# A change to a kernel

A Trainium2 kernel in Tile. Each change is traced through the code before it is run; then its result is given, and at the end why.

## The inputs

From the reference program:

~~~python
D_MODEL = 1024
BATCH = 1
SEQ = 256
DEPTH = 2
GRID_W = 64
CTX_LEN = 256
NORM_EPS = 1e-6
ROPE_THETA = 10000.0
Q_BLOCK = 128
GDN_HEADS = 8
GDN_DK = 64
GDN_DV = 64
GDN_CONV = 5
GDN_CHUNK = 64
GDN_QK_W = GDN_HEADS * GDN_DK
GDN_V_W = GDN_HEADS * GDN_DV
MLA_HEADS = 8
MLA_NOPE = 64
MLA_ROPE = 32
MLA_V = 64
MLA_Q_LORA = 256
MLA_KV_LORA = 128
NA_HEADS = 8
NA_DIM = 64
NA_WIN_H = 8
NA_WIN_W = 16
NA_W = NA_HEADS * NA_DIM
GQA_HEADS = 8
GQA_KV_HEADS = 2
GQA_DIM = 64
D_FF = -(-(8 * D_MODEL) // (3 * 256)) * 256
EVEN_SPLITS = (2 * GDN_QK_W + GDN_V_W, GDN_V_W, 2 * GDN_HEADS, 2 * GDN_HEADS, MLA_Q_LORA, MLA_KV_LORA, MLA_ROPE)
ODD_SPLITS = (NA_W, NA_W, NA_W, GQA_HEADS * GQA_DIM, GQA_KV_HEADS * GQA_DIM, GQA_KV_HEADS * GQA_DIM)
IN_EVEN = sum(EVEN_SPLITS)
IN_ODD = sum(ODD_SPLITS)
MIX_EVEN = GDN_V_W + MLA_HEADS * MLA_V
MIX_ODD = NA_W + GQA_HEADS * GQA_DIM
N_EVEN = (DEPTH + 1) // 2
N_ODD = DEPTH // 2
HEAD_DIM = 64
ATTN_WIDTH = D_MODEL // 2
KV_HEADS = 2
def setup_inputs(seed=0):
    out = dict(first_inputs(seed))
    for name, value in second_inputs(seed + 1).items():
        if name != "x":
            out[name + "_2"] = value
    return out
def setup_inputs(seed=0):
    import zlib
    import numpy as np
    out = dict(_drawn_inputs(seed))
    spreads = {}
    factors = {'mla_q_norm': 4.703,
     'mla_kv_norm': 2.98,
     'na_rpb': 12.351,
     'gqa_q_norm': 4.458,
     'gqa_k_norm': 4.477,
     'conv_ln_b_2': 4.665,
     'gdn_out_norm': 2.921}
    for name, (base, spread) in spreads.items():
        noise = np.random.default_rng([zlib.crc32(name.encode()), seed]).standard_normal(out[name].shape)
        drawn = base * np.exp(spread * noise) if base else spread * noise
        out[name] = jnp.asarray(drawn.astype(out[name].dtype))
    for name, factor in factors.items():
        out[name] = (out[name] * factor).astype(out[name].dtype)
    return out
~~~

## The kernel

This version passes the check below. Parts that the changes do not touch are left out, as marked.

~~~python
import math
from contextlib import ExitStack
import numpy as np
import concourse.bass as bass
import concourse.tile as tile
from concourse import mybir
from concourse._compat import with_exitstack
F32 = mybir.dt.float32
FR = mybir.dt.float32r
BF = mybir.dt.bfloat16
I32 = mybir.dt.int32
AF = mybir.ActivationFunctionType
ALU = mybir.AluOpType
AX = mybir.AxisListType
PSUM = bass.MemoryType.PSUM
DRAM = bass.MemoryType.DRAM
D = 1024
S = 256
EPS = 1e-6
NEG = -1.0e30
def _consts():
    packs = {}
    def put(pack, name, a):
        a = np.asarray(a, np.float32).reshape(128, -1)
        packs.setdefault(pack, []).append((name, a))
# ... lines 26 to 43 left out
    def axial(rot):
        t = np.arange(S)
        n = rot // 4
        inv = (10000.0 ** (-(np.arange(n, dtype=np.float32)) / np.float32(n))).astype(np.float32)
        row = (t // 64).astype(np.float32)
        col = (t % 64).astype(np.float32)
        ang = np.concatenate([row[:, None] * inv, col[:, None] * inv], -1).astype(np.float32)
        cs, sn = np.cos(ang.astype(np.float64)), np.sin(ang.astype(np.float64))
        full = np.concatenate([cs, cs, -sn, sn], -1)
        return full.reshape(2, 128, 2 * rot).transpose(1, 0, 2)
# ... lines 54 to 79 left out
CONST, COFF = _consts()
class Ctx:
    pass
def load_const(K, pack, pool):
    t = sbt(K, [128, CONST[pack].shape[1]], F32, "const_" + pack, 1, pool)
    K.nc.gpsimd.dma_start(t, K.ins["const_" + pack])
    K.cst[pack] = t
def const(K, n):
    pack, a, b = COFF[n]
    return K.cst[pack][:, a:b]
def setup(K, tc, ctx, ins, out):
    K.nc = tc.nc
    K.tc = tc
    K.ins = ins
    K.out = out
    K.n = 0
    K.sb = ctx.enter_context(tc.tile_pool(name="sb", bufs=1))
    K.cur = K.sb
    K.dr = ctx.enter_context(tc.tile_pool(name="dr", bufs=1, space=DRAM))
    K.cst = {}
    K.open = []
    K.np = 2
    K.c = lambda n: const(K, n)
def nm(K, s="t"):
    K.n += 1
    return f"{s}{K.n}"
def sbt(K, shape, dt=F32, tag=None, bufs=1, pool=None):
    return (pool or K.sb).tile(shape, dt, name=nm(K, tag or "u"), tag=tag or nm(K, "one"), bufs=bufs)
def cut(K, shape, dt=F32, tag=None, bufs=1):
    return sbt(K, shape, dt, tag, bufs, K.cur)
class Pool:
    def __init__(self, K, name, side="left"):
        self.K, self.name, self.side = K, name, side
    def __enter__(self):
        K = self.K
        self.cm = K.tc.tile_pool(name=nm(K, self.name), bufs=1, reuse_waits="tile", side=self.side)
        p = self.cm.__enter__()
        self.old = K.cur
        K.cur = p
        return p
    def __exit__(self, *a):
        self.K.cur = self.old
        return self.cm.__exit__(*a)
def opened(K, name, side="left"):
    cm = K.tc.tile_pool(name=nm(K, name), bufs=1, reuse_waits="tile", side=side)
    p = cm.__enter__()
    K.open.append((p, cm))
    return p
def closed(K, p):
    for q, cm in K.open:
        if q is p:
            cm.__exit__(None, None, None)
class On:
    def __init__(self, K, pool):
        self.K, self.pool = K, pool
    def __enter__(self):
        self.old, self.K.cur = self.K.cur, self.pool
    def __exit__(self, *a):
        self.K.cur = self.old
class Banks:
    def __init__(self, K, kinds, alias=()):
        self.K, self.kinds, self.alias = K, kinds, dict(alias)
    def __enter__(self):
        K = self.K
        self.cm = K.tc.tile_pool(name=nm(K, "ps"), bufs=1, space=PSUM, reuse_waits="tile")
        K.ps = self.cm.__enter__()
        K.kinds, K.alias = self.kinds, self.alias
    def __exit__(self, *a):
        return self.cm.__exit__(*a)
def bank(K, kind):
    kind = K.alias.get(kind, kind)
    return K.ps.tile([128, 512], F32, name=nm(K, kind), tag=kind, bufs=K.kinds[kind])
def acc(K):
    return bank(K, "acc")
def aux(K):
    return bank(K, "aux")
KG = 2
class Weights:
    def __init__(self, K, pool, rb, hb, tag=""):
        self.K, self.tag = K, tag
        self.raws, self.parts, self.nr = [], [], 0
        self.pool = pool
        self.add(pool, rb, hb)
    def add(self, pool, rb, hb):
        self.raws.append((pool, rb))
        self.parts.append((pool, hb))
        self.order()
    def drop(self):
        self.raws.pop()
        self.parts.pop()
        self.order()
    def order(self):
        def spread(xs):
            at = [((i + 0.5) / n, j) for j, (_, n) in enumerate(xs) for i in range(n)]
            return [xs[j] for _, j in sorted(at)]
        self.ro, self.po = spread(self.raws), spread(self.parts)
    def tiles(self):
        K = self.K
        rp, rn = self.ro[self.nr % len(self.ro)]
        pp, pn = self.po[self.nr % len(self.po)]
        self.nr += 1
        return (sbt(K, [128, KG, 512], F32, "wraw", rn, rp), sbt(K, [128, KG, 512], FR, "whi" + self.tag, pn, pp),
                sbt(K, [128, KG, 512], FR, "wlo" + self.tag, pn, pp))
    def cut(self, raw, hi, lo, eng):
        self.K.nc.scalar.copy(hi, raw)
        (eng or self.K.nc.vector).tensor_tensor(lo, raw, hi.bitcast(F32), op=ALU.subtract)
    def load(self, w, kt0, nk, c0, wd, eng=None):
        raw, hi, lo = self.tiles()
        self.K.nc.sync.dma_start(raw[:, :nk, :wd],
                                 w[kt0 * 128:(kt0 + nk) * 128, c0:c0 + wd].rearrange("(k p) n -> p k n", p=128))
        self.cut(raw[:, :nk, :wd], hi[:, :nk, :wd], lo[:, :nk, :wd], eng)
        return hi, lo
    def load2(self, wa, wb, kt0, c0):
        raw, hi, lo = self.tiles()
        for i, w in enumerate((wa, wb)):
            self.K.nc.sync.dma_start(raw[:, :, i * 256:(i + 1) * 256],
                                     w[kt0 * 128:(kt0 + KG) * 128, c0:c0 + 256].rearrange("(k p) n -> p k n", p=128))
        self.cut(raw, hi, lo, None)
        return hi, lo
def split(K, hi, lo, src, hi_eng=None):
    nc = K.nc
    (hi_eng or nc.scalar.copy)(hi, src)
    nc.vector.tensor_tensor(lo, src, hi.bitcast(F32), op=ALU.subtract)
def newton(K, v, post=1.0, tag=""):
    nc = K.nc
# ... lines 205 to 216 left out
    return y
def rsqrt(K, ss, scale, eps, post=1.0, tag=""):
    p, n = ss.shape[0], ss.shape[-1]
    v = sbt(K, [128, 1 if n == 1 else 64], F32, "rsv%d" % (n == 1) + tag, 2)[:, :n][:p]
    K.nc.vector.tensor_scalar(v, ss, float(scale), float(eps), op0=ALU.mult, op1=ALU.add)
    return newton(K, v, post, tag)
def rstd2(K, ss, tag=""):
    v = sbt(K, [128, 1], F32, "rsv1" + tag, 2)
    K.nc.vector.tensor_scalar(v, ss[:, 0:1], ss[:, 1:2], D * EPS, op0=ALU.add, op1=ALU.add)
    return newton(K, v, math.sqrt(D), tag)
def mod_begin(K):
# ... lines 228 to 231 left out
    nc.scalar.activation(e, cc, AF.Tanh, scale=0.5)
# ... lines 233 to 240 left out
    K.grow = [[K.dr.tile([2, D], F32, name=f"grow{l}{i}") for i in range(2)] for l in range(2)]
    K.modc = [sbt(K, [128, 2, 48]) for l in range(2)]
def mod_chunk(K, W, pool, l, n, both=False):
    nc = K.nc
    ps = bank(K, "gv")
    row = sbt(K, [5, 512], F32, "mrow", 1, pool)
    nc.gpsimd.dma_start(row[4:5, :], K.ins["b_mod"][l, n * 512:(n + 1) * 512].unsqueeze(0))
    for g in range(0, 8, KG):
        hi, lo = W.load(K.ins["w_mod"][l], g, KG, n * 512, 512, nc.gpsimd if both and g % 4 else None)
        for k in range(KG):
            kt = g + k
            nc.tensor.matmul(ps[:4, :], K.cl[:, kt, :], hi[:, k, :], start=(kt == 0), stop=False)
            nc.tensor.matmul(ps[:4, :], K.cl[:, kt, :], lo[:, k, :], start=False, stop=(kt == 7))
    nc.scalar.copy(row[:4, :], ps[:4, :])
    sec, half = divmod(n, 2)
    sel = K.c("sel")[:5, :]
    ps = bank(K, "gv")
    if sec in (2, 5):
        i = sec // 3
# ... lines 260 to 268 left out
    dst = K.modc[l][:, :, f0:f0 + 4]
    src = ps[:, :8].rearrange("p (f s) -> p s f", s=2)
    if sec in (1, 4):
        gain = K.col("pre")[:, (l * 2 + sec // 3) * 8 + half * 4:(l * 2 + sec // 3) * 8 + half * 4 + 4]
        nc.vector.scalar_tensor_tensor(dst, src, 1.0, bc(gain, [128, 2, 4], 1), op0=ALU.add, op1=ALU.mult)
    else:
        nc.vector.tensor_copy(dst, src)
def gate_row(K, l, s, i):
    t = cut(K, [128, D])
    K.nc.gpsimd.dma_start(t, K.grow[l][i][s].partition_broadcast(128))
    return t
def coef_mod(K, l, i, s):
    m = K.modc[l]
    sh, sc = 24 * i, 24 * i + 8
    return lambda k: (m[:, s, sc + k:sc + k + 1], m[:, s, sh + k:sh + k + 1])
def rstd_of(K, h, junk, scale=1.0 / D, eps=EPS):
    nc = K.nc
    ss = sbt(K, [128, 1], F32, "ss", 8)
    nc.scalar.activation(junk, h, AF.Square, accum_out=ss)
    return rsqrt(K, ss, scale, eps)
def to_features(K, x, coef, hi, lo, t):
    nc = K.nc
    tk = slice(t * 128, (t + 1) * 128)
    for k4 in range(0, 8, 4):
        ps = aux(K)
        for k in range(4):
            nc.tensor.transpose(ps[:, k * 128:(k + 1) * 128], x[:, (k4 + k) * 128:(k4 + k + 1) * 128], K.ident)
        src = ps.rearrange("p (k t) -> p k t", k=4)
        if coef is not None:
            u = cut(K, [128, 4, 128], F32, "u32", 2)
            for k in range(4):
                a, b = coef(k4 + k)
                nc.scalar.activation(u[:, k, :], ps[:, k * 128:(k + 1) * 128], AF.Identity, scale=a, bias=b)
            src = u
        split(K, hi[:, k4:k4 + 4, tk], lo[:, k4:k4 + 4, tk], src)
def norm_tile(K, h, ss, coef, hi, lo, t, row=None):
    r = rstd2(K, ss, "n")
    x = cut(K, [128, D], F32, "xn", 2)
    for q in range(2):
        cs = slice(q * 512, q * 512 + 512)
        if row is not None:
            K.nc.vector.scalar_tensor_tensor(x[:, cs], h[:, cs], r, row[:, cs], op0=ALU.mult, op1=ALU.mult)
        else:
            K.nc.vector.tensor_scalar_mul(x[:, cs], h[:, cs], r)
    to_features(K, x, coef, hi, lo, t)
def squares(K, h, ss, q, tag="sqj"):
    j = cut(K, [128, 512], F32, tag, 1)
    K.nc.scalar.activation(j, h[:, q * 512:q * 512 + 512], AF.Square, accum_out=ss[:, q:q + 1])
def post_norm(K, G, hdst, after, sq=True, T=2):
    nc = K.nc
    ys, sss = {}, {}
    def consume(c, t, ps):
        if t not in ys:
            ys[t] = cut(K, [128, D], F32, "y", T)
            sss[t] = cut(K, [128, 2], F32, "yss", 4)
        y, ss = ys[t], sss[t]
        cs = slice(c * 512, c * 512 + 512)
        junk = cut(K, [128, 512], F32, "yj", 1)
        nc.scalar.activation(junk, ps, AF.Square, accum_out=ss[:, c:c + 1])
        nc.vector.tensor_tensor(y[:, cs], ps, G(t)[:, cs], op=ALU.mult)
        if c == 1:
            r = rstd2(K, ss, "p")
            s2 = cut(K, [128, 2], F32, "hss", 4)
            h = hdst(t)
            for q in range(2):
                cq = slice(q * 512, q * 512 + 512)
                nc.vector.scalar_tensor_tensor(h[:, cq], y[:, cq], r, h[:, cq], op0=ALU.mult, op1=ALU.add)
                if sq:
                    squares(K, h, s2, q)
            after(t, s2)
    return consume
def mm3(K, ps, ah, al, bh, bl, start, stop):
    mm = K.nc.tensor.matmul
    mm(ps, ah, bh, start=start, stop=False)
    mm(ps, ah, bl, start=False, stop=False)
    mm(ps, al, bh, start=False, stop=stop)
def kts(xh, xl, n=None):
    return [(xh[:, k, :], xl[:, k, :]) for k in range(n or xh.shape[1])]
def by_chunk(nc_, T):
    return [(c, t) for c in range(nc_) for t in range(T)]
def linear_tok(K, W, xs, w, chunks, order, consume, kord=None):
    KT = len(xs)
    kord = kord or list(range(KT))
    ws = {}
    for ci, t in order:
        c0, wd = chunks[ci]
        if ci not in ws:
            gs = sorted({kt // KG for kt in kord}, key=lambda g: min(kord.index(k) for k in range(g * KG, min(KT, g * KG + KG))))
            ws[ci] = {g: W.load(w, g * KG, min(KG, KT - g * KG), c0, wd) for g in gs}
        ps = acc(K)
        tk = slice(t * 128, (t + 1) * 128)
        for i, kt in enumerate(kord):
            wh, wl = ws[ci][kt // KG]
            mm3(K, ps[:, :wd], xs[kt][0][:, tk], xs[kt][1][:, tk], wh[:, kt % KG, :wd], wl[:, kt % KG, :wd],
                i == 0, i == KT - 1)
        consume(ci, t, ps)
def linear_feat(K, W, xh, xl, w, KT, c0, fts, T, consume):
    for i0 in range(0, len(fts), 4):
        nf = min(4, len(fts) - i0)
        f0 = fts[i0]
        ws = [W.load(w, g, min(KG, KT - g), c0 + f0 * 128, nf * 128) for g in range(0, KT, KG)]
        for f in range(nf):
            ps = acc(K)
            fs = slice(f * 128, (f + 1) * 128)
            for kt in range(KT):
                wh, wl = ws[kt // KG]
                mm3(K, ps[:, :T], wh[:, kt % KG, fs], wl[:, kt % KG, fs], xh[:, kt, :T], xl[:, kt, :T],
                    kt == 0, kt == KT - 1)
            consume(f0 + f, ps)
def linear_deep(K, W, src, w, KT, lags, consume):
    G = range(0, KT, KG)
    for c in range(2):
        pss = {t: acc(K) for t in range(len(lags))}
        held = {}
        lag = lags if c else [0] * len(lags)
        for i in range(len(G) + max(lag)):
            if i < len(G):
                nk = min(KG, KT - G[i])
                held[i] = W.load(w, G[i], nk, c * 512, 512) + src(G[i], nk)
            for t in range(len(lags)):
                j = i - lag[t]
                if not 0 <= j < len(G):
                    continue
                wh, wl, xh, xl = held[j]
                tk = slice(t * 128, (t + 1) * 128)
                nk = min(KG, KT - G[j])
                for k in range(nk):
                    mm3(K, pss[t], xh[:, k, tk], xl[:, k, tk], wh[:, k, :], wl[:, k, :],
                        G[j] + k == 0, G[j] + k == KT - 1)
                if j == len(G) - 1:
                    consume(c, t, pss[t])
def feat_split(K, hi, lo, ps, scale=1.0):
    if scale == 1.0:
        return split(K, hi, lo, ps)
    K.nc.scalar.mul(hi, ps, float(scale))
    K.nc.vector.scalar_tensor_tensor(lo, ps, float(scale), hi.bitcast(F32), op0=ALU.mult, op1=ALU.subtract)
def heads_T(K, src, hi, lo, T, scale=1.0):
    ps = aux(K)
    for t in range(T):
        K.nc.tensor.transpose(ps[:, t * 128:(t + 1) * 128], src(t), K.ident)
    feat_split(K, hi, lo, ps[:, :T * 128], scale)
def attend(K, pair, t, score, v, O, scale=1.0):
    nc = K.nc
    sm = cut(K, [128, 2], F32, "sm", 4)
    pts = []
    for hh in range(2):
        h = 2 * pair + hh
        ps, nmx = score(h, t, bank(K, "s"))
        n = ps.shape[-1]
        if nmx is None:
            nmx = cut(K, [128, 1], F32, "nmx", 6)
            nc.vector.tensor_reduce(nmx, ps, axis=AX.X, op=ALU.max, negate=True)
        if scale != 1.0:
            nc.vector.tensor_scalar_mul(nmx, nmx, float(scale))
        p = cut(K, [128, 512], F32, "p", K.np)
        nc.scalar.activation(p[:, :n], ps, AF.Exp, bias=nmx, scale=float(scale), accum_out=sm[:, hh:hh + 1])
        tp = bank(K, "tp")
        for j in range(n // 128):
            nc.tensor.transpose(tp[:, j * 128:(j + 1) * 128], p[:, j * 128:(j + 1) * 128], K.ident)
        pt = cut(K, [128, 512], F32, "pt", K.np)
        if hh:
            nc.vector.tensor_copy(pt[:, :n], tp[:, :n])
        else:
            nc.scalar.copy(pt[:, :n], tp[:, :n])
        pts.append((pt, n // 128))
    po = bank(K, "po")
    for hh in range(2):
        pt, nj = pts[hh]
# ... lines 437 to 441 left out
    nc.vector.tensor_tensor(O.rearrange("p (h d) -> p h d", h=2), po[:, :128].rearrange("p (h d) -> p h d", h=2),
                            bc(r, [128, 2, 64], 2), op=ALU.mult)
def out_features(K, O, hi, lo, k0, t):
    n = O.shape[-1] // 128
    ps = aux(K)
    for k in range(n):
        K.nc.tensor.transpose(ps[:, k * 128:(k + 1) * 128], O[:, k * 128:(k + 1) * 128], K.ident)
    tk = slice(t * 128, (t + 1) * 128)
    split(K, hi[:, k0:k0 + n, tk], lo[:, k0:k0 + n, tk], ps[:, :n * 128].rearrange("p (k t) -> p k t", k=n))
def bc(ap, shape, axis):
    return ap.unsqueeze(axis).to_broadcast(shape)
def l0_inproj_small(K, W):
    ws = [W.load(K.ins["w_in_even"], g, KG, 2048, 448) for g in range(0, 8, KG)]
    pss = [bank(K, k) for k in ("g", "g", "g", "po")]
    for kt in range(8):
        wh, wl = ws[kt // KG]
        for t in range(4):
            tk = slice(t * 128, (t + 1) * 128)
            mm3(K, pss[t][:, :448], K.uh[:, kt, tk], K.ul[:, kt, tk], wh[:, kt % KG, :448], wl[:, kt % KG, :448],
                kt == 0, kt == 7)
    for t in range(4):
        K.nc.scalar.copy(K.small[:, t, :], pss[t][:, :448])
def l0_first_norm(K, mods):
    nc = K.nc
    X = cut(K, [128, 4, D], F32)
# ... lines 467 to 475 left out
    for k in range(8):
        ps = acc(K)
        xk = X[:, :, k * 128:(k + 1) * 128]
        for t in range(4):
            nc.tensor.transpose(ps[:, t * 128:(t + 1) * 128], xk[:, t, :], K.ident)
        ps = ps.rearrange("p (t c) -> p t c", t=4)
# ... lines 482 to 493 left out
def l0_mla(K, O):
    nc = K.nc
    sm = K.small
    qh, ql = cut(K, [128, 2, 512], FR), cut(K, [128, 2, 512], FR)
    ch, cl = cut(K, [128, 512], FR), cut(K, [128, 512], FR)
    kh = [cut(K, [128, 512], FR) for _ in range(2)]
# ... lines 500 to 522 left out
        ps = acc(K)
# ... lines 524 to 533 left out
        nc.vector.scalar_tensor_tensor(l, ps, g, h.bitcast(F32), op0=ALU.mult, op1=ALU.subtract)
    WK, WQ = Weights(K, K.cur, 1, 1, "k"), Weights(K, K.cur, 1, 1, "q")
    wkh, wkl = WK.load(K.ins["w_kv"], 0, 2, 0, 512)
    for t in range(4):
        ps = acc(K)
# ... lines 539 to 541 left out
    scale = 96.0 ** -0.5
    wq = None
    for pair in range(4):
# ... lines 545 to 563 left out
        for t in range(4):
            n = 256 if t < 2 else 512
            def score(h, t, ps):
                q1, q2, k1, k2 = heads[h]
                tk = slice(t * 128, (t + 1) * 128)
                mm3(K, ps[:, :n], q1[:, tk], q2[:, tk], k1[:, :n], k2[:, :n], True, True)
                return ps[:, :n], None
            attend(K, pair, t, score, lambda h, j: vt[:, j, h * 64:(h + 1) * 64],
                   O[:, t, pair * 128:(pair + 1) * 128], scale)
def gdn_conv(K, W, f0, nf, silu):
    nc = K.nc
    cw = K.col("conv").rearrange("p (c j) -> p c j", j=5)
    def consume(f, ps):
        x = K.xcs[f % 2]
        nc.scalar.copy(x[:, :, 2:258], ps.rearrange("p (s t) -> p s t", s=2))
        o = cut(K, [128, 2, 256], F32, "cvo", 2)
        nc.vector.tensor_scalar_mul(o, x[:, :, 0:256], cw[:, f, 0:1])
        for j in range(1, 5):
            nc.vector.scalar_tensor_tensor(o, x[:, :, j:j + 256], cw[:, f, j:j + 1], o, op0=ALU.mult, op1=ALU.add)
        s = cut(K, [128, 512], F32, "cvs", 2)
        of = o.rearrange("p s t -> p (s t)")
        if silu:
            nc.scalar.activation(s, of, AF.Silu)
        else:
            nc.scalar.activation(s, of, AF.Tanh, scale=0.5)
            nc.vector.scalar_tensor_tensor(s, s, 1.0, of, op0=ALU.add, op1=ALU.mult)
        tp = bank(K, "tp")
        for t in range(4):
            nc.tensor.transpose(tp[:, t * 128:(t + 1) * 128], s[:, t * 128:(t + 1) * 128], K.ident)
        dst = K.qkv[f // 4][:, :, (f % 4) * 128:(f % 4 + 1) * 128]
        nc.scalar.mul(dst, tp.rearrange("p (t c) -> p t c", t=4), 1.0 if silu else 0.5)
    linear_feat(K, W, K.uh, K.ul, K.ins["w_in_even"], 8, 0, list(range(f0, f0 + nf)), 512, consume)
def gdn_gate(K, W):
    nc = K.nc
    def consume(ci, t, ps):
        g = cut(K, [128, 512], F32, "cvs", 2)
        e = cut(K, [128, 8, 64], F32, "cvo", 2)
        ef = e.rearrange("p h v -> p (h v)")
        nc.scalar.mul(g, ps, 0.5)
        nc.scalar.activation(ef, g, AF.Tanh)
        nc.vector.scalar_tensor_tensor(ef, ef, 1.0, g, op0=ALU.add, op1=ALU.mult)
        nc.gpsimd.tensor_tensor(e, e, bc(K.row("out_norm"), [128, 8, 64], 1), op=ALU.mult)
        nc.gpsimd.dma_start(K.gated[t], ef)
    linear_tok(K, W, kts(K.uh, K.ul), K.ins["w_in_even"], [(1536, 512)], [(0, t) for t in range(4)], consume)
# ... lines 608 to 631 left out
    nc.scalar.activation(e, ab, AF.Exp, scale=-1.0)
# ... lines 633 to 649 left out
    K.g, K.beta = g, beta
    K.eg, K.ekd, K.glc = [], [], []
    for d, sx in enumerate("fb"):
        gd = g[:, :, d * 8:(d + 1) * 8]
        ps = aux(K)
# ... lines 655 to 671 left out
def gdn_matrices(K):
    nc = K.nc
    for t in (1, 0, 3, 2):
# ... lines 675 to 694 left out
        for d, sx in enumerate("fb"):
            R = cut(K, [128, 8, 64], F32, "gR", 2)
# ... lines 697 to 702 left out
            E = cut(K, [128, 8, 64], F32, "gE", 2)
            nc.scalar.activation(E, ps.rearrange("p (h c) -> p h c", h=8), AF.Exp)
            nc.gpsimd.tensor_tensor(E, E, bc(K.beta[:, t, dh], [128, 8, 64], 2), op=ALU.mult)
            Q = cut(K, [128, 8, 64], F32, "gQ", 2)
# ... lines 707 to 711 left out
def gdn_invert(K):
    nc = K.nc
    L = cut(K, [128, 2, 1024], F32, "gL")
    X = cut(K, [128, 2, 1024], F32, "gX")
    l0 = cut(K, [128, 1024], F32, "b4", 2)
    nc.gpsimd.memset(X, 0.0)
    for d in range(2):
        nc.gpsimd.memset(X[:, d, 0:1024:33], 1.0)
        scr = K.dr.tile([4, 32, 32, 32], F32, name=f"scr{d}")
# ... lines 721 to 736 left out
    for d in (1, 0):
        P = K.P[d]
        scr = K.dr.tile([4, 32, 32, 32], F32, name=f"scx{d}")
# ... lines 740 to 745 left out
        XT = cut(K, [128, 4, 8, 32], F32, "b4", 2)
        Y = cut(K, [128, 4, 8, 32], F32, "b4", 2)
# ... lines 748 to 778 left out
def gdn_operands(K, d, t):
    nc = K.nc
    q, k, v = K.qkv
    P = K.P[d]
# ... lines 783 to 787 left out
    nc.vector.tensor_tensor(ke, tv(k), sc(K.eg[d]), op=ALU.mult)
    nc.vector.tensor_tensor(qe, tv(q), sc(K.eg[d]), op=ALU.mult)
# ... lines 790 to 807 left out
    Q = cut(K, [128, 8, 64], F32, "gQ", 2)
    nc.sync.dma_start(Q, K.Qd[d, t].rearrange("p (h c) -> p h c", h=8))
    return u, wq, kd, Q
def gdn_o(K, t, a, o, ps):
    if (t, a) in K.owritten:
        K.nc.vector.tensor_tensor(K.O[o, t, :], K.O[o, t, :], ps[o], op=ALU.add)
    else:
        K.owritten.add((t, a))
        K.nc.scalar.copy(K.O[o, t, :], ps[o])
# ... lines 817 to 823 left out
        ps = aux(K)
# ... lines 825 to 847 left out
def gdn_run(K):
    K.owritten = set()
    for i in range(4):
        for d in range(2):
            t = i if d == 0 else (1, 0, 3, 2)[i]
            ops = gdn_operands(K, d, t)
            for a in ((0, 1) if d == 0 else (1, 0)):
                gdn_state(K, d, i == 0 and a == d, t, a, *ops, K.S[d])
# ... lines 856 to 879 left out
def ffn_feat(K, W, l, T, hT, between):
    nc = K.nc
    wg, wu = K.ins["w_ffn_gate"][l], K.ins["w_ffn_up"][l]
    for f0 in range(0, 22, 2):
        ps4 = [acc(K) for _ in range(4)]
        def mms(cs, g, wh, wl, js):
            for j in js:
                fs = slice(j % 2 * 256 + j // 2 * 128, j % 2 * 256 + j // 2 * 128 + 128)
                for k in range(KG):
                    mm3(K, ps4[j][:, cs], wh[:, k, fs], wl[:, k, fs], K.uh[:, g + k, cs], K.ul[:, g + k, cs],
                        g + k == 0, g + k == 7)
# ... lines 891 to 903 left out
        between(f0 // 2)
def ffn_tok(K, W, T, xs, ws, nf, act, mh, ml):
    for c0 in range(0, nf, 512):
        wd = min(512, nf - c0)
# ... lines 908 to 910 left out
            def mms(t, g, wh, wl):
                tk = slice(t * 128, (t + 1) * 128)
                for k in range(KG):
                    mm3(K, pt[t][:, :wd], xs[g + k][0][:, tk], xs[g + k][1][:, tk], wh[:, k, :wd], wl[:, k, :wd],
                        g + k == 0, g + k == 7)
# ... lines 916 to 931 left out
def per_head_norm(K, x, H, g):
    nc = K.nc
    sq = cut(K, [128, 8, 64], F32, "phs", 1)
    ss = cut(K, [128, 8], F32, "phn", 2)
    nc.scalar.activation(sq[:, :H], x, AF.Square)
    nc.vector.tensor_reduce(ss[:, :H], sq[:, :H], axis=AX.X, op=ALU.add)
    r = rsqrt(K, ss[:, :H], 1.0 / 64, EPS)
    nc.vector.tensor_tensor(x, x, bc(r, [128, H, 64], 2), op=ALU.mult)
    nc.gpsimd.tensor_tensor(x, x, bc(g, [128, H, 64], 1), op=ALU.mult)
def rope_tok(K, x, H, n, cc, ns, eng, tag):
    hf = n // 2
    a = cut(K, [128, H, n], F32, tag + "a", 1)
    b = cut(K, [128, H, n], F32, tag + "b", 1)
    eng.tensor_tensor(a, x[:, :, :n], bc(cc, [128, H, n], 1), op=ALU.mult)
    eng.tensor_tensor(b[:, :, :hf], x[:, :, hf:n], bc(ns[:, :hf], [128, H, hf], 1), op=ALU.mult)
    eng.tensor_tensor(b[:, :, hf:], x[:, :, :hf], bc(ns[:, hf:], [128, H, hf], 1), op=ALU.mult)
    eng.tensor_tensor(x[:, :, :n], a, b, op=ALU.add)
def pairs_T(K, x, n, hi, lo, tk, scale=1.0):
    ps = aux(K)
    for p in range(n):
        K.nc.tensor.transpose(ps[:, p * 128:(p + 1) * 128], x[:, p * 128:(p + 1) * 128], K.ident)
    feat_split(K, hi[:, :n, tk], lo[:, :n, tk], ps[:, :n * 128].rearrange("p (q t) -> p q t", q=n), scale)
def score_of(K, qh, ql, kh, kl, n, r, tk, ps):
    mm3(K, ps[:, :n], qh[r, tk], ql[r, tk], kh[r, :n], kl[r, :n], True, True)
    return ps[:, :n]
def l1_mixer(K, W, oh, ol):
    nc = K.nc
    w = K.ins["w_in_odd"][0]
    xs = kts(K.uh, K.ul)
    kh, kl = cut(K, [128, 4, 512], FR), cut(K, [128, 4, 512], FR)
    qh, ql = cut(K, [128, 4, 256], FR), cut(K, [128, 4, 256], FR)
# ... lines 963 to 966 left out
    def tok(t):
        return slice(t * 128, (t + 1) * 128)
    def consume(ci, t, ps):
        if ci == 2:
            nc.scalar.copy(vn[:, t, :], ps)
            return
        x = cut(K, [128, 512], F32, "lx", 3)
        if ci == 4:
            nc.scalar.copy(x[:, :256], ps[:, :256])
            nc.gpsimd.tensor_copy(vg[:, t, :], x[:, 128:256])
            xv = x[:, :128].rearrange("p (h d) -> p h d", h=2)
            per_head_norm(K, xv, 2, K.row("gqa_kn"))
            if t >= 2:
                rope_tok(K, xv, 2, 64, rt[:, t - 2, :64], rt[:, t - 2, 64:], nc.gpsimd, "rk")
            kd = cut(K, [128, 2, 2, 64], F32, "lkd", 2)
            nc.vector.tensor_copy(kd, bc(xv, [128, 2, 2, 64], 2))
            pairs_T(K, kd.rearrange("p g x d -> p (g x d)"), 2, gkh, gkl, tok(t))
            return
        nc.scalar.copy(x, ps)
        if ci == 0:
            pairs_T(K, x, 4, qh, ql, tok(t - 2), 0.125)
        elif ci == 1:
            pairs_T(K, x, 4, kh, kl, tok(t))
        else:
            xv = x.rearrange("p (h d) -> p h d", h=8)
            per_head_norm(K, xv, 8, K.row("gqa_qn"))
            rope_tok(K, xv, 8, 64, rt[:, t - 2, :64], rt[:, t - 2, 64:], nc.gpsimd, "rq")
            pairs_T(K, x, 4, gqh, gql, tok(t - 2), 0.125)
    chunks = [(0, 512), (512, 512), (1024, 512), (1536, 512), (2048, 256)]
    O = [cut(K, [128, 1024]) for _ in range(2)]
    def na(t):
        for pair in range(4):
            def score(h, t, ps):
                b = cut(K, [128, 256], F32, "nab", 4)
                nc.gpsimd.dma_start(b, K.ins["rpbx"][h, t * 128:(t + 1) * 128, :])
                r = slice((h % 2) * 64, (h % 2) * 64 + 64)
                ps = score_of(K, qh[:, pair], ql[:, pair], kh[:, pair], kl[:, pair], 512, r, tok(t), ps)
                nc.vector.tensor_tensor(ps[:, 256:], ps[:, 256:], b, op=ALU.add)
                return ps, None
            attend(K, pair, t, score, lambda h, j: vn[:, j, h * 64:h * 64 + 64], O[t][:, pair * 128:(pair + 1) * 128])
    def gqa(t):
        for pair in range(4):
            g = pair // 2
            def score(h, t, ps):
                r = slice((h % 2) * 64, (h % 2) * 64 + 64)
                return score_of(K, gqh[:, pair], gql[:, pair], gkh[:, g], gkl[:, g], 512, r, tok(t), ps), None
            attend(K, pair, t, score, lambda h, j: vg[:, j, g * 64:g * 64 + 64],
                   O[t][:, 512 + pair * 128:640 + pair * 128])
    linear_tok(K, W, xs, w, chunks, [(c, t) for c in (1, 2) for t in range(4)] + [(0, 2), (0, 3)],
               consume)
    na(0)
    linear_tok(K, W, xs, w, chunks, [(4, t) for t in range(4)] + [(3, 2), (3, 3)], consume)
# ... lines 1019 to 1023 left out
def rope2_tables(K):
# ... lines 1025 to 1031 left out
    K.rc, K.rs = cut(K, [128, 2, 16]), cut(K, [128, 2, 16])
# ... lines 1033 to 1037 left out
    for sine in (False, True):
# ... lines 1039 to 1051 left out
        else:
            nc.scalar.activation(K.rc[:, :, 0:8], r, AF.Sin)
            nc.vector.tensor_copy(K.rc[:, :, 8:16], K.rc[:, :, 0:8])
def s_conv(K, i, oh, ol):
    nc = K.nc
    dw = K.col("dw").rearrange("p (l c j) -> p l c j", l=2, j=31)
# ... lines 1058 to 1070 left out
    def pool(c, ps):
# ... lines 1072 to 1075 left out
        for lev in range(2 if c == 0 else 4):
            nxt = s[lev % 2]
            last = lev == (1 if c == 0 else 3)
            r = slice(64, 128) if last else slice(0, 128)
            lo = 2 * step - 1
            nc.vector.tensor_tensor(nxt[r, lo:], cur[r, lo:], cur[r, lo - step:272 - step], op=ALU.add)
            prev, cur, step = cur, nxt, 2 * step
        x = cut(K, [128, 256], F32, "plx", 1)
# ... lines 1084 to 1086 left out
        nc.vector.tensor_tensor(x, x, u[:, 16:], op=ALU.subtract)
        po = aux(K)
        for q in range(2):
            r = slice(q * 64, q * 64 + 64)
            nc.tensor.matmul(po[r, :256], gw[r, c, :], x[r, :], start=True, stop=True)
        y = cut(K, [128, 256], F32, "ply", 1)
        nc.vector.tensor_scalar_mul(y, po[:, :256], psc[:, i, c:c + 1])
        split(K, oh[:, 6 + c, :], ol[:, 6 + c, :], y)
    def conv(c):
        o = cv[:, c, :]
        if c == 1:
            nc.gpsimd.tensor_scalar(o, yp[:, c, 0:256], dw[:, i, c, 0:1], dwb[:, i, c:c + 1], op0=ALU.mult, op1=ALU.add)
            for j in range(1, 31):
                m = cut(K, [128, 256], F32, "cvm", 2)
                nc.gpsimd.tensor_scalar(m, yp[:, c, j:j + 256], dw[:, i, c, j:j + 1], None, op0=ALU.mult)
                nc.gpsimd.tensor_tensor(o, o, m, op=ALU.add)
            return
        nc.vector.tensor_scalar(o, yp[:, c, 0:256], dw[:, i, c, 0:1], dwb[:, i, c:c + 1], op0=ALU.mult, op1=ALU.add)
        for j in range(1, 31):
            nc.vector.scalar_tensor_tensor(o, yp[:, c, j:j + 256], dw[:, i, c, j:j + 1], o, op0=ALU.mult, op1=ALU.add)
    def finish():
        y = cut(K, [128, 2, 256])
        back = acc(K)
        for t in range(2):
            tk = slice(t * 128, t * 128 + 128)
            ps = aux(K)
            for c in range(2):
                nc.tensor.transpose(ps[:, c * 128:(c + 1) * 128], cv[:, c, tk], K.ident)
            st, mv = cut(K, [128, 6], F32, "bst", 2), cut(K, [128, 2], F32, "bmv", 2)
            nc.vector.bn_stats(st, ps[:, :256])
            nc.vector.bn_aggr(mv, st)
            r = rsqrt(K, mv[:, 1:2], 1.0, 1e-5)
            x = cut(K, [128, 256], F32, "lnx", 2)
            nc.vector.tensor_scalar(x, ps[:, :256], mv[:, 0:1], r, op0=ALU.subtract, op1=ALU.mult)
            for c in range(2):
                nc.tensor.transpose(back[:, c * 256 + t * 128:c * 256 + t * 128 + 128], x[:, c * 128:(c + 1) * 128], K.ident)
        for c in range(2):
            th, z = cut(K, [128, 256], F32, "cth", 2), cut(K, [128, 256], F32, "cz", 2)
            nc.vector.tensor_scalar(z, back[:, c * 256:c * 256 + 256], lng[:, i, c:c + 1], lnb[:, i, c:c + 1],
                                    op0=ALU.mult, op1=ALU.add)
            nc.scalar.activation(th, z, AF.Tanh, scale=0.5)
            nc.vector.scalar_tensor_tensor(y[:, c, :], th, 1.0, z, op0=ALU.add, op1=ALU.mult)
        for d in range(2):
            po = aux(K)
            for c in range(2):
                nc.tensor.matmul(po[:, :256], pw[:, c, d * 128:(d + 1) * 128], y[:, c, :], start=(c == 0), stop=(c == 1))
            feat_split(K, oh[:, 4 + d, :], ol[:, 4 + d, :], po[:, :256], 0.5)
    def consume(f, ps):
        if f < 2:
            nc.scalar.mul(a[:, f, :], ps[:, :256], 0.5)
        elif f < 4:
            th = cut(K, [128, 256], F32, "cth", 2)
            nc.scalar.activation(th, ps[:, :256], AF.Tanh, scale=0.5)
            nc.vector.scalar_tensor_tensor(yp[:, f - 2, 30:], th, 1.0, a[:, f - 2, :], op0=ALU.add, op1=ALU.mult)
        else:
            pool(f - 4, ps)
    return consume, conv, finish
def s_index(K, U, idx):
    nc = K.nc
    ih, il = cut(K, [128, 256], FR), cut(K, [128, 256], FR)
    wi = cut(K, [128, 2, 16])
    for t in range(2):
        x = U[:, t, 768:1856].rearrange("p (h d) -> p h d", d=64)
        rope_tok(K, x, 17, 16, K.rc[:, t, :], K.rs[:, t, :], nc.vector, "ri")
        nc.vector.tensor_scalar_mul(wi[:, t, :], U[:, t, 1856:1872], 1.0 / 32)
        kd = cut(K, [128, 2, 64], F32, "ikd", 2)
        nc.vector.tensor_copy(kd, bc(U[:, t, 1792:1856], [128, 2, 64], 1))
        pairs_T(K, kd.rearrange("p x d -> p (x d)"), 1, ih.unsqueeze(1), il.unsqueeze(1), slice(t * 128, t * 128 + 128))
    for quad in range(4):
        qs = []
        for x in range(2):
            qh, ql = cut(K, [128, 256], FR, "iqh", 4), cut(K, [128, 256], FR, "iql", 4)
            c0 = 768 + (quad * 2 + x) * 128
            heads_T(K, lambda t: U[:, t, c0:c0 + 128], qh, ql, 2)
            qs.append((qh, ql))
        for t in range(2):
            n = 128 * (t + 1)
            for hh in range(2):
                r = slice(hh * 64, hh * 64 + 64)
                ps = acc(K)
                for x in range(2):
                    mm3(K, ps[:, x * 256:x * 256 + n], qs[x][0][r, t * 128:t * 128 + 128], qs[x][1][r, t * 128:t * 128 + 128],
                        ih[r, :n], il[r, :n], True, True)
                rl = cut(K, [128, 2, 256], F32, "irl", 3)
                nc.scalar.activation(rl[:, :, :n], ps.rearrange("p (x s) -> p x s", x=2)[:, :, :n], AF.Relu)
                for x in range(2):
                    h = quad * 4 + x * 2 + hh
                    if quad == 0 and hh == 0 and x == 0:
                        nc.vector.tensor_scalar_mul(idx[t][:, :n], rl[:, x, :n], wi[:, t, h:h + 1])
                    else:
                        nc.vector.scalar_tensor_tensor(idx[t][:, :n], rl[:, x, :n], wi[:, t, h:h + 1], idx[t][:, :n],
                                                       op0=ALU.mult, op1=ALU.add)
def s_topk(K, t, idx):
    nc = K.nc
    n = 128 * (t + 1)
    ca = K.c("causal").rearrange("p (t s) -> p t s", t=2)[:, t, :n]
    wk = idx[t][:, :n]
    nc.vector.tensor_tensor(wk, wk, ca, op=ALU.add)
    m8 = cut(K, [128, 8], F32, "m8", 2)
    for _ in range(8):
        nc.vector.max(m8, wk)
        nc.vector.match_replace(wk, m8, wk, -3.0e38)
    nc.vector.tensor_scalar(wk, wk, -2.0e38, NEG, op0=ALU.is_gt, op1=ALU.mult)
    nc.vector.tensor_tensor(wk, wk, ca, op=ALU.add)
def s_mixer(K, W, i, xh, xl, oh, ol):
    nc = K.nc
    w = K.ins["w_in_2"][i]
    U = cut(K, [128, 2, 1872])
    idx = [cut(K, [128, 256]) for _ in range(2)]
    chunks = [(1360, 512), (848, 512), (336, 512), (0, 336)]
    def consume(ci, t, ps):
        c0, wd = chunks[ci]
        nc.scalar.copy(U[:, t, c0:c0 + wd], ps[:, :wd])
    xs = kts(xh, xl)
    linear_tok(K, W, xs, w, chunks, by_chunk(3, 2), consume)
    s_index(K, U, idx)
    for t in range(2):
        s_topk(K, t, idx)
    linear_tok(K, W, xs, w, chunks, [(3, 0), (3, 1)], consume)
    kh, kl = cut(K, [128, 2, 256], FR), cut(K, [128, 2, 256], FR)
    qh, ql = cut(K, [128, 4, 256], FR), cut(K, [128, 4, 256], FR)
    for t in range(2):
        x = U[:, t, 0:640].rearrange("p (h d) -> p h d", d=64)
        rope_tok(K, x, 10, 16, K.rc[:, t, :], K.rs[:, t, :], nc.gpsimd, "rq")
        kd = cut(K, [128, 2, 2, 64], F32, "akd", 2)
        nc.vector.tensor_copy(kd, bc(U[:, t, 512:640].rearrange("p (h d) -> p h d", d=64), [128, 2, 2, 64], 2))
        tk = slice(t * 128, t * 128 + 128)
        pairs_T(K, kd.rearrange("p g x d -> p (g x d)"), 2, kh, kl, tk)
        pairs_T(K, U[:, t, 0:512], 4, qh, ql, tk, 0.125)
    cons, conv, finish = s_conv(K, i, oh, ol)
    linear_feat(K, W, xh, xl, w, 8, 1872, list(range(6)), 256, cons)
    conv(1)
    O = [cut(K, [128, 512]) for _ in range(2)]
    def att(t):
        n = 128 * (t + 1)
        for pair in range(4):
            g = pair // 2
            def score(h, t, ps):
                r = slice((h % 2) * 64, (h % 2) * 64 + 64)
                ps = score_of(K, qh[:, pair], ql[:, pair], kh[:, g], kl[:, g], n, r, slice(t * 128, t * 128 + 128), ps)
                nc.vector.tensor_tensor(ps, ps, idx[t][:, :n], op=ALU.add)
                return ps, None
            attend(K, pair, t, score, lambda h, j: U[:, j, 640 + g * 64:704 + g * 64],
                   O[t][:, pair * 128:(pair + 1) * 128])
        out_features(K, O[t], oh, ol, 0, t)
    att(0)
    att(1)
    conv(0)
    finish()
def ple_product(K, W, i, pp):
    nc = K.nc
    ph, pl = cut(K, [128, 2, 256], FR), cut(K, [128, 2, 256], FR)
    pt = cut(K, [128, 2, 256])
    nc.gpsimd.dma_start(pt, K.ins["p_2"][i, 0].rearrange("(t p) f -> p t f", p=128))
    for t in range(2):
        pairs_T(K, pt[:, t, :], 2, ph, pl, slice(t * 128, t * 128 + 128))
    def consume(c, t, ps):
        nc.scalar.copy(pp[:, t, c * 512:c * 512 + 512], ps)
    linear_tok(K, W, kts(ph, pl), K.ins["ple_proj_2"][i], [(0, 512), (512, 512)], by_chunk(2, 2), consume)
def ple(K, W, i, xh, xl, pp, h, after=None, out=None):
    nc = K.nc
    sss = {}
    def consume(c, t, ps):
        cs = slice(c * 512, c * 512 + 512)
        e = cut(K, [128, 512], F32, "ple", 2)
        nc.scalar.activation(e, ps, AF.Tanh, scale=0.5)
        nc.vector.scalar_tensor_tensor(e, e, 1.0, pp[:, t, cs], op0=ALU.add, op1=ALU.mult)
        nc.vector.scalar_tensor_tensor(h[t][:, cs], e, 0.5, h[t][:, cs], op0=ALU.mult, op1=ALU.add)
        if out is not None:
            nc.sync.dma_start(out[0, t * 128:(t + 1) * 128, cs], h[t][:, cs])
        else:
            if t not in sss:
                sss[t] = cut(K, [128, 2], F32, "yss", 4)
            squares(K, h[t], sss[t], c)
            if c == 1:
                after(t, sss[t])
    linear_tok(K, W, kts(xh, xl), K.ins["ple_gate_2"][i], [(0, 512), (512, 512)], by_chunk(2, 2), consume)
@with_exitstack
def body(ctx, tc, ins, out, dbg=None, stop=None):
    K = Ctx()
    setup(K, tc, ctx, ins, out)
    K.dbg = (lambda n, ap: dbg(K, n, ap)) if dbg else (lambda n, ap: None)
# ... lines 1269 to 1272 left out
    K.col = lambda n: cols[:, _COLS[n][0]:_COLS[n][1]]
    load_const(K, "id", K.sb)
    K.ident = K.c("ident")
    rows = sbt(K, [128, ins["rows"].shape[1]])
    nc.gpsimd.dma_start(rows, ins["rows"][0].partition_broadcast(128))
    K.row = lambda n: rows[:, _ROWS[n][0]:_ROWS[n][1]]
    K.Qd = {(d, t): K.dr.tile([128, 512], F32, name=f"Qd{d}{t}") for d in range(2) for t in range(4)}
    K.gated = [K.dr.tile([128, 512], F32, name=f"gated{t}") for t in range(4)]
# ... lines 1281 to 1285 left out
def l0_mixer(K, W, Om):
    nc = K.nc
    with Pool(K, "c0") as c0:
        load_const(K, "l0", c0)
        K.ones = cut(K, [128, 64])
        nc.gpsimd.memset(K.ones, 1.0)
        K.S = [cut(K, [128, 4, 128]) for _ in range(2)]
# ... lines 1293 to 1343 left out
def layer0(K):
    nc = K.nc
    ins = K.ins
    K.W = W = Weights(K, opened(K, "w", "right"), 2, 2)
    pmo = opened(K, "mo", "right")
    Om = sbt(K, [128, 4, 512], pool=pmo)
    with Banks(K, {"g": 3, "s": 2, "tp": 1, "po": 1, "gv": 1}, {"acc": "s", "aux": "g"}):
        l0_mixer(K, W, Om)
    K.ph = opened(K, "h")
    h = [sbt(K, [128, D], pool=K.ph) for _ in range(2)]
    K.px5 = opened(K, "x5")
    K.uh, K.ul = sbt(K, [128, 8, 512], FR, pool=K.px5), sbt(K, [128, 8, 512], FR, pool=K.px5)
    K.phc = opened(K, "hc")
# ... lines 1357 to 1362 left out
    with Banks(K, {"acc": 5, "aux": 2, "gv": 1}):
        with Pool(K, "tmp"):
# ... lines 1365 to 1374 left out
            G = [gate_row(K, 0, s, 0) for s in range(2)]
# ... lines 1376 to 1381 left out
        with Pool(K, "ff"):
# ... lines 1383 to 1386 left out
            with Pool(K, "ffd"):
                G = [gate_row(K, 0, s, 1) for s in range(2)]
                def src(g, nk):
                    xh, xl = cut(K, [128, KG, 512], FR, "dxh", 3), cut(K, [128, KG, 512], FR, "dxl", 3)
                    split(K, xh[:, :nk], xl[:, :nk], hT[:, g:g + nk, :])
                    return xh, xl
# ... lines 1393 to 1401 left out
def silu_mul(K):
    def act(m, pg, pu):
        K.nc.scalar.activation(m, pg, AF.Silu)
        K.nc.vector.tensor_tensor(m, pu, m, op=ALU.mult)
    return act
def relu_square(K):
    def act(m, p):
        K.nc.scalar.activation(m, p, AF.Relu)
        K.nc.vector.tensor_tensor(m, m, m, op=ALU.mult)
    return act
def mix_banks(K):
    return Banks(K, {"acc": 2, "aux": 1, "s": 2, "tp": 2, "po": 1})
def ffn_banks(K):
    return Banks(K, {"acc": 5, "aux": 3})
def layer1(K, h):
    nc = K.nc
    ins = K.ins
    W = K.W
    K.px = opened(K, "w", "right")
    W.add(K.px, 1, 2)
    with Pool(K, "l1o"):
        load_const(K, "rest", K.cur)
        oh, ol = cut(K, [128, 8, 256], FR), cut(K, [128, 8, 256], FR)
# ... lines 1425 to 1432 left out
        K.uh, K.ul = sbt(K, [128, 8, 256], FR, pool=pa), sbt(K, [128, 8, 256], FR, pool=pa)
        K.pa = pa
        K.px = opened(K, "w", "right")
        W.add(K.px, 2, 5)
        with Pool(K, "tmp"):
            G = gate_row(K, 1, 0, 0)
# ... lines 1439 to 1444 left out
    with Pool(K, "ff"):
# ... lines 1446 to 1449 left out
        with Pool(K, "tmp"):
            G = gate_row(K, 1, 0, 1)
            R = row_tile(K, ins["norm_mix_pre_2"][0])
# ... lines 1453 to 1456 left out
def row_tile(K, ap):
    t = cut(K, [128, D])
    K.nc.gpsimd.dma_start(t, ap.partition_broadcast(128))
    return t
def second(K, h):
    nc = K.nc
    ins = K.ins
    W = K.W
    xh, xl = K.uh, K.ul
# ... lines 1466 to 1470 left out
    for i in range(2):
        with Pool(K, "so"):
# ... lines 1473 to 1487 left out
            with Pool(K, "tmp"):
                G = row_tile(K, ins["norm_mix_post_2"][i])
                R = row_tile(K, ins["norm_mlp_pre_2"][i])
# ... lines 1491 to 1496 left out
        with Pool(K, "ff"):
# ... lines 1498 to 1500 left out
            with Pool(K, "tmp"):
                G = row_tile(K, ins["norm_mlp_post_2"][i])
# ... lines 1503 to 1507 left out
        with Pool(K, "tmp"):
            if i == 0:
                R = row_tile(K, ins["norm_mix_pre_2"][1])
# ... lines 1511 to 1522 left out
_DIRECT = ["x", "ctx", "w_mod", "b_mod", "w_ffn_gate", "w_ffn_up", "w_ffn_down", "w_in_odd", "w_out_odd",
           "p_2", "positions_2", "w_in_2", "conv_pw_2", "pool_w_2", "w_out_2", "w_up_2", "w_down_2",
           "ple_proj_2", "ple_gate_2", "norm_mix_post_2", "norm_mlp_post_2", "norm_mix_pre_2", "norm_mlp_pre_2"]
_SQUEEZE = ["w_in_even", "w_out_even"]
def _cols(v):
    v = np.asarray(v)
    return np.moveaxis(v.reshape(v.shape[:-1] + (-1, 128)), -1, 0)
def _na_index():
    q = np.arange(S)
    qr, qc = q[:, None] // 64, q[:, None] % 64
    kr, kc = q[None, :] // 64, q[None, :] % 64
    start = np.clip(qc - 8, 0, 64 - 16)
    inside = (kc >= start) & (kc < start + 16)
    at = (kr - qr + 7) * 31 + (kc - qc + 15)
    return np.where(inside, at, 15 * 31)
# ... lines 1538 to 1569 left out
_ROWS = {"a_log": (0, 16), "dt_bias": (16, 32), "out_norm": (32, 96), "gqa_qn": (96, 160), "gqa_kn": (160, 224)}
_COLS = {}
# ... lines 1572 to 1576 left out
def kernel(**inputs):
# ... lines 1578 to 1581 left out
    for name, a in _arrays(inputs).items():
        arrays[f"in_{name}_dram"] = a
        ins[name] = nc.dram_tensor(f"in_{name}_dram", a.shape, mybir.dt.from_np(a.dtype), kind="ExternalInput").ap()
    out = nc.dram_tensor("out_0_dram", (1, S, D), F32, kind="ExternalOutput").ap()
# ... lines 1586 to 1590 left out
~~~

## The check

Each version is built for the chip and then run in the instruction-level simulator with its race detector on. The run must end, and the outputs must be finite and agree with the reference within bounds. A version can fail by a data race, a semaphore race, a deadlock, NaN or inf, wrong values, a read of memory that it has not written, or a refusal by the build. The simulator fills memory that was never written with NaN and refuses most reads of bytes that still belong to an earlier tile. Tile gives a tile its slot at its first write; tiles of one tag take their slots in the order in which the code first writes them, while other ready work may be reordered; a deadlock over slots is found when the kernel is built. The race detector takes semaphore waits and drains, with what follows from them, as order. Queue order serves between TensorE's matmuls and transposes, except in the row-tile case below; on another engine it does not order a compute instruction's write after an earlier compute instruction's read, whatever the distance. It also counts as data races, when nothing orders them, two engines on one PSUM bank and 32-partition quadrant, reads included; two matmuls from different row tiles of one tiling mode into one bank and quadrant; and two Pool instructions in which different Q7 cores both read or both write the same 16 partitions, the cores being counted from each operand's start partition. A wait on an engine's compute instruction covers its earlier compute instructions. Most reads of SBUF or PSUM bytes last written under another tensor's name are refused, padding included.

## Change 1, to the kernel above

~~~diff
--- before.py
+++ after.py
@@ -101,6 +101,8 @@
     K.np = 2
     K.c = lambda n: const(K, n)
 def nm(K, s="t"):
+    import traceback
+    if K.n == 2562: print("".join(traceback.format_stack()[-6:]))
     K.n += 1
     return f"{s}{K.n}"
 def sbt(K, shape, dt=F32, tag=None, bufs=1, pool=None):
@@ -362,12 +364,12 @@
             mm3(K, ps[:, :wd], xs[kt][0][:, tk], xs[kt][1][:, tk], wh[:, kt % KG, :wd], wl[:, kt % KG, :wd],
                 i == 0, i == KT - 1)
         consume(ci, t, ps)
-def linear_feat(K, W, xh, xl, w, KT, c0, fts, T, consume):
+def linear_feat(K, W, xh, xl, w, KT, c0, fts, T, consume, order=None):
     for i0 in range(0, len(fts), 4):
         nf = min(4, len(fts) - i0)
         f0 = fts[i0]
         ws = [W.load(w, g, min(KG, KT - g), c0 + f0 * 128, nf * 128) for g in range(0, KT, KG)]
-        for f in range(nf):
+        for f in order or range(nf):
             ps = acc(K)
             fs = slice(f * 128, (f + 1) * 128)
             for kt in range(KT):
@@ -402,8 +404,8 @@
         return split(K, hi, lo, ps)
     K.nc.scalar.mul(hi, ps, float(scale))
     K.nc.vector.scalar_tensor_tensor(lo, ps, float(scale), hi.bitcast(F32), op0=ALU.mult, op1=ALU.subtract)
-def heads_T(K, src, hi, lo, T, scale=1.0):
-    ps = aux(K)
+def heads_T(K, src, hi, lo, T, scale=1.0, ps=None):
+    ps = aux(K) if ps is None else ps
     for t in range(T):
         K.nc.tensor.transpose(ps[:, t * 128:(t + 1) * 128], src(t), K.ident)
     feat_split(K, hi, lo, ps[:, :T * 128], scale)
@@ -1157,13 +1159,13 @@
         for x in range(2):
             qh, ql = cut(K, [128, 256], FR, "iqh", 4), cut(K, [128, 256], FR, "iql", 4)
             c0 = 768 + (quad * 2 + x) * 128
-            heads_T(K, lambda t: U[:, t, c0:c0 + 128], qh, ql, 2)
+            heads_T(K, lambda t: U[:, t, c0:c0 + 128], qh, ql, 2, ps=bank(K, "tp"))
             qs.append((qh, ql))
         for t in range(2):
             n = 128 * (t + 1)
             for hh in range(2):
                 r = slice(hh * 64, hh * 64 + 64)
-                ps = acc(K)
+                ps = bank(K, "s")
                 for x in range(2):
                     mm3(K, ps[:, x * 256:x * 256 + n], qs[x][0][r, t * 128:t * 128 + 128], qs[x][1][r, t * 128:t * 128 + 128],
                         ih[r, :n], il[r, :n], True, True)
@@ -1198,11 +1200,13 @@
         c0, wd = chunks[ci]
         nc.scalar.copy(U[:, t, c0:c0 + wd], ps[:, :wd])
     xs = kts(xh, xl)
-    linear_tok(K, W, xs, w, chunks, by_chunk(3, 2), consume)
+    cons, conv, finish = s_conv(K, i, oh, ol)
+    linear_feat(K, W, xh, xl, w, 8, 1872, list(range(4)), 256, cons, [1, 3, 0, 2])
+    linear_tok(K, W, xs, w, chunks, by_chunk(2, 2), consume)
     s_index(K, U, idx)
     for t in range(2):
         s_topk(K, t, idx)
-    linear_tok(K, W, xs, w, chunks, [(3, 0), (3, 1)], consume)
+    linear_tok(K, W, xs, w, chunks, [(2, 0), (2, 1), (3, 0), (3, 1)], consume)
     kh, kl = cut(K, [128, 2, 256], FR), cut(K, [128, 2, 256], FR)
     qh, ql = cut(K, [128, 4, 256], FR), cut(K, [128, 4, 256], FR)
     for t in range(2):
@@ -1213,9 +1217,9 @@
         tk = slice(t * 128, t * 128 + 128)
         pairs_T(K, kd.rearrange("p g x d -> p (g x d)"), 2, kh, kl, tk)
         pairs_T(K, U[:, t, 0:512], 4, qh, ql, tk, 0.125)
-    cons, conv, finish = s_conv(K, i, oh, ol)
-    linear_feat(K, W, xh, xl, w, 8, 1872, list(range(6)), 256, cons)
     conv(1)
+    conv(0)
+    linear_feat(K, W, xh, xl, w, 8, 1872, [4, 5], 256, cons)
     O = [cut(K, [128, 512]) for _ in range(2)]
     def att(t):
         n = 128 * (t + 1)
@@ -1230,9 +1234,8 @@
                    O[t][:, pair * 128:(pair + 1) * 128])
         out_features(K, O[t], oh, ol, 0, t)
     att(0)
+    finish()
     att(1)
-    conv(0)
-    finish()
 def ple_product(K, W, i, pp):
     nc = K.nc
     ph, pl = cut(K, [128, 2, 256], FR), cut(K, [128, 2, 256], FR)
~~~

### Trace

1. The diff, hunk by hunk.
   - `nm`: imports `traceback` and prints the stack when `K.n == 2562`. No tile, tag or instruction.
   - `linear_feat`: new `order=None`; the loop over `f` runs `order or range(nf)`.
   - `heads_T`: new `ps=None`, falling back to `aux(K)`.
   - `s_index`: the query transposes move to tag "tp", the score products to tag "s".
   - `s_mixer`, first part: `s_conv` moves to the front; features 0 to 3 are made first in order `[1, 3, 0, 2]`; `by_chunk(3, 2)` becomes `by_chunk(2, 2)`.
   - `s_mixer`, second product: chunk 2 joins chunk 3 after `s_topk`.
   - `s_mixer`, convolutions: `conv(1)`, `conv(0)`, then features 4 and 5.
   - `s_mixer`, end: `finish()` sits between `att(0)` and `att(1)`.

2. `nm`. The print sits before `K.n += 1`, so names and counts are unchanged. It emits text once at build time and no instruction.

3. `linear_feat` order. With `list(range(4))`, `nf` is 4 and `f0` is 0. The trips are f = 1, 3, 0, 2, with `fs` 128:256, 384:512, 0:128, 256:384.
   - Does a consumer read a half not yet produced? f = 1 writes `a[:, 1, :]`. f = 3 reads `a[:, f - 2, :]` = `a[:, 1, :]` and writes `yp[:, 1, 30:]`. f = 0 writes `a[:, 0, :]`, then f = 2 reads it. Each producer precedes its consumer in the trace, so Tile sees each dependency.
   - For `[4, 5]`: `nf` = 2, `f0` = 4, weight columns from 1872 + 512 = 2384, width 256; `consume` gets 4 and 5 and calls `pool(0)` and `pool(1)`. With `order` None the range is 0, 1. Indices hold.
   - Each call takes four weight groups, as the six-feature form took per block. Features 4 and 5 were already a separate block with `f0` = 4, so the number of loads is the same.

4. PSUM banks in `s_index`. `mix_banks` gives acc 2, aux 1, s 2, tp 2, po 1, eight banks in all. That `second` opens `mix_banks` around `s_mixer` is in left-out lines, but `attend` inside `s_mixer` already needs "s", "tp" and "po", so those kinds exist there.
   - "tp": transposes fill 0:128 and 128:256, then `feat_split` reads 256 columns and the bank is released. Two slots rotate over eight uses with nothing held across.
   - "s": for t = 0, n = 128, the products write 0:128 and 256:384; the Relu reads exactly `[:, x, :128]`, the same columns. For t = 1, n = 256 fills 0:512. The written and read columns agree.
   - Both x products in a bank use `start=True` groups one after the other. The second start clears bits over the bank by the Trainium skill's PSUM page, but not data, and the first group is already complete. The row slice `r` is the same for both, so no pair of row tiles meets within a tile. A different `hh` takes a new tile, whose first write comes after the release of the tile that last held its slot.

5. Which columns of `U` exist when `s_index` reads them? `chunks = [(1360, 512), (848, 512), (336, 512), (0, 336)]` is untouched by the diff. `by_chunk(2, 2)` gives (0,0), (0,1), (1,0), (1,1).
   - (0, t): `nc.scalar.copy(U[:, t, c0:c0 + wd], ...)` writes 1360:1872.
   - (1, t): writes 848:1360.
   - Together, 848:1872 for both t. Columns 336:848 belong to chunk 2, which formerly came before `s_index` and is now issued after `s_topk`.

6. The reads in `s_index`. `x = U[:, t, 768:1856].rearrange("p (h d) -> p h d", d=64)` has 17 heads. Head 0 is 768:832, head 1 is 832:896, head 2 is 896:960, head 16 is 1792:1856.
   - `rope_tok(K, x, 17, 16, ...)` starts with `eng.tensor_tensor(a, x[:, :, :n], ...)` at n = 16. For head 0 it reads 768:784; for head 1 it reads 832:848. Both lie below 848. For head 2 it reads 896:912, which is written, and the last head reads 1792:1808, also written.
   - Could another line write 768:848 first? `U` is a fresh `cut(K, [128, 2, 1872])` with no memset. Before this point the only printed writer is `consume`, for chunks 0 and 1. `s_conv` does not receive `U`, so its left-out lines cannot reach it.
   - Could Tile move the chunk 2 copy ahead? Program order puts the read first, so dependency tracking makes the later copy a write after a read, and it must wait. Reordering cannot supply the data.
   - So the first VectorE instruction of `rope_tok` at t = 0 reads 32 columns per partition that `U` never wrote.

7. Later reads of the same hole. `heads_T` at quad 0, x = 0 has `c0` = 768 and transposes 768:896. After the rope write to 768:784 and 832:848, columns 784:832 are still unwritten, so this is a second bad read. At x = 1, `c0` = 896 and the data is sound. Even if the bytes were finite, query heads 0 and 1 of the index would be wrong.

8. The later copy of chunk 2 writes 336:848 and so replaces the rotated 768:784 and 832:848. Nothing after `s_index` in the printed code reads `U` above 768 (`att` reads 640:768 and the rope reads 0:640), so that overwrite alone does no harm.

9. Convolutions and `finish`. `conv(1)` and `conv(0)` read `yp[:, c, ...]` after features 3 and 2 wrote `30:`. The left pad and the allocations of `yp` and `cv` are in left-out lines of `s_conv`, which now run earlier but still before every use. `finish` reads `cv[:, c, tk]` for c = 0, 1, both traced before it. It holds one "acc" tile, `back`, beside rotating "aux" tiles; no other "acc" tile is requested inside it, so two slots suffice. It writes `oh` rows 4 and 5, `pool` writes 6 and 7, and `out_features` writes 0 to 3.

10. Could the build stop first? No new tag or larger tile appears in SBUF, and every rotating tile in steps 4 and 9 is released without needing a later one of its tag. The new orders show no cycle over slots. The weight slot counts in `second` are not fully printed, but the held group count per block is unchanged at four.

11. Weighing. The certain fault is step 6: on every schedule, `rope_tok` in `s_index` reads `U` columns 768:784 and 832:848 before chunk 2 writes them. Whether those bytes are fresh NaN or left from an earlier tile, the simulator meets an unwritten or foreign read there, ahead of any comparison of outputs. A slot deadlock at build is a lesser possibility that no printed line supports. The forecast is a failure by a read of unwritten memory.

Verdict before the run: it reads memory that it has not written, or goes out of bounds (chance of passing: 3 in 100).

### Result

The version read memory that it had not written, or went out of bounds.

~~~text
RuntimeError: Attempt to read data for sbuf tensor u2563_11816 (id: 1887) accessed memory that's potentially conflicting with
  - u2231_10233 (line 109, id: 1621)
~~~

## Trying a fix

Steps 5 to 7 found this fault: `u2563_11816` is most likely the untagged `U`, read in `s_index` at 768:848 where the bytes last belonged to `u2231_10233`, likewise from `sbt`, line 109. Columns 768:1872 must come first; that is 1104, so three chunks; 0:768 stays deferred.

~~~diff
--- before.py
+++ after.py
@@ -1196,5 +1196,5 @@
     U = cut(K, [128, 2, 1872])
     idx = [cut(K, [128, 256]) for _ in range(2)]
-    chunks = [(1360, 512), (848, 512), (336, 512), (0, 336)]
+    chunks = [(1360, 512), (848, 512), (768, 80), (256, 512), (0, 256)]
     def consume(ci, t, ps):
         c0, wd = chunks[ci]
@@ -1203,9 +1203,9 @@
     cons, conv, finish = s_conv(K, i, oh, ol)
     linear_feat(K, W, xh, xl, w, 8, 1872, list(range(4)), 256, cons, [1, 3, 0, 2])
-    linear_tok(K, W, xs, w, chunks, by_chunk(2, 2), consume)
+    linear_tok(K, W, xs, w, chunks, by_chunk(3, 2), consume)
     s_index(K, U, idx)
     for t in range(2):
         s_topk(K, t, idx)
-    linear_tok(K, W, xs, w, chunks, [(2, 0), (2, 1), (3, 0), (3, 1)], consume)
+    linear_tok(K, W, xs, w, chunks, [(3, 0), (3, 1), (4, 0), (4, 1)], consume)
     kh, kl = cut(K, [128, 2, 256], FR), cut(K, [128, 2, 256], FR)
     qh, ql = cut(K, [128, 4, 256], FR), cut(K, [128, 4, 256], FR)
~~~

All columns from 768 to 1872 are written for both tiles before `s_index`, and 0:768 before its rope and `attend`. No chunk overlaps another. The extra chunk makes four more weight loads per mixer, but still only four groups per chunk, so the slots should suffice. The risk is a second fault behind the first, in the moved convolution or left-out lines. Chance of passing: 87 in 100.

The patched version passed the check.

The patch cures the fault: `U` columns 768:1872 are now written before `s_index` reads them. The pass fits the reading of the tile as `U`, though no run tested the three changed lines singly, nor was the patched version run on a chip. It keeps 0:768 deferred and gives up only the deferral of 768:848. The fifth chunk costs four more weight loads per mixer. The printed code shows no second place to mend.

## Why change 1 failed

The deciding rule comes from the stated check: most reads of bytes last written under another tensor's name are refused. Before the change, `by_chunk(3, 2)` wrote columns down to 336 before `s_index`, so the chunk edge at 848 did not matter.

A chip would be harmed too (not run): by the code, index query head 0 (768:832) would be built wholly and head 1 (832:896) partly from stale bytes, so the scores that choose the top keys would be wrong.

The trace in hindsight. Steps 5 and 6 decided it and hold: coverage of 848:1872 against a read starting at 768. Step 11 left open fresh NaN or an earlier tile's bytes, and the message settles it as an earlier tile's. The second bad read in step 7 goes with the same repair. The patched version keeps the "tp" and "s" banks, the order `[1, 3, 0, 2]` and the moved `finish()`, so its pass supports steps 3, 4 and 9 in the simulator. Steps 4, 9 and 10 rested partly on left-out lines of `second` and `s_conv`.

To carry over. When a product that fills one tile by column chunks is split around a consumer, list the column range each chunk writes and check that the chunks written before the consumer cover every column it reads, since a slice such as 768:1856 can straddle a chunk edge at 848.
